# Adaptive-norm block: bidirectional gated recurrence plus attention with gated merge

A Trainium2 kernel in Tile, and a series of changes to it. Each change is traced through the code, then its result is given.

Inside the `st` pool the kernel computes the adaptive scale and shift, writes the modulated tokens into `xH` and `xL` as a high and a low part, and starts the first projections; `mm3` forms each product of two split operands from three matmuls. Eight calls of `pair` process sixteen recurrence heads two at a time, and `weave` interleaves each with the projections for the next pair (the last with those for the merge gates), using `pj` banks for projections and the `ps` tags for everything else. Each pair's result goes to `bH` and `bL`, which `part_a` projects and multiplies by the merge gates in `y`; attention, `part_b` and the final norm follow. PE (and SP inside `st`) keeps the written order under `manual_schedule`, the other engines may be reordered, and a tile waits for a slot of its tag until the earlier tile's accesses are over. The `hp` pool opens when `st` closes and reuses its bytes.

## The inputs

The reference program's inputs, by name, type and shape:

~~~text
x: float32 [1, 256, 2048]
c: float32 [1, 2048]
ctx: float32 [1, 256, 2048]
c_ctx: float32 [2048]
w_ada: float32 [1, 2048, 6144]
b_ada: float32 [1, 6144]
norm_gain: float32 [1, 2048]
w_in: float32 [1, 2048, 19456]
b_merge: float32 [1, 2, 2048]
lb_logits_fwd: float32 [2, 2048]
lb_logits_bwd: float32 [2, 2048]
hgrn_norm_gain: float32 [1, 2048]
w_o_hgrn: float32 [1, 2048, 2048]
sink_logits: float32 [1, 16]
w_o_attn: float32 [1, 2048, 2048]
w_out: float32 [1, 2048, 2048]
final_norm_gain: float32 [2048]
~~~

## The kernel

This version passes the check below. Parts that the changes do not touch are left out, as marked.

~~~python
from contextlib import ExitStack
import concourse.bass as bass
import concourse.tile as tile
from concourse import mybir
from concourse._compat import with_exitstack
F32 = mybir.dt.float32
F32R = mybir.dt.float32r
U8 = mybir.dt.uint8
AF = mybir.ActivationFunctionType
ALU = mybir.AluOpType
PSUM = bass.MemoryType.PSUM
P = 128
D = 2048
T = 256
KT = D // P
HD = 128
EPS = 1e-6
NEG = -3.0e38
PRIO = 100000
C_Q, C_K, C_V, C_G = 0, 2048, 2560, 3072
C_HQ, C_FF, C_FB, C_HI, C_HG = 5120, 7168, 9216, 11264, 13312
C_MA, C_MB = 15360, 17408
K_ID = 0
K_COS = 128
K_SIN = K_COS + 2 * HD
K_TRI = K_SIN + 2 * HD
K_END = K_TRI + 2 * P
LEVELS = (1, 2, 4, 8, 16, 32, 64)
@with_exitstack
def block_kernel(ctx: ExitStack, tc: tile.TileContext, x, c, cx, c_ctx, w_ada, b_ada, norm_gain, w_in,
# ... lines 31 to 33 left out
    def pl(name, bufs=1, **kw):
        return tc.tile_pool(name=name, bufs=bufs, **kw)
# ... lines 36 to 42 left out
    def row_bcast(src, n):
        return bass.AP(src.tensor, src.offset, [[0, P], [1, n]])
    def wload(w, row0, nk, col0, ncol, rp=None):
        raw = (rp or wp).tile([P, 1024], F32, tag="raw", name="raw", bufs=8 if rp else 4)
        rv = raw[:, : len(col0) * nk * ncol].rearrange("p (g k c) -> p g k c", g=len(col0), k=nk)
        for g, co in enumerate(col0):
            nc.sync.dma_start(rv[:, g], w[row0: row0 + nk * P, co: co + ncol].rearrange("(k p) c -> p k c", p=P))
        return raw, rv
    def wchunk(w, row0, nk, col0, ncol):
        cl = col0 if isinstance(col0, tuple) else (col0,)
        raw, rv = wload(w, row0, nk, cl, ncol)
        h = wp.tile([P, 1024], F32R, tag="wh", name="wh", bufs=3)
        lo = wp.tile([P, 1024], F32R, tag="wl", name="wl", bufs=3)
        n = len(cl) * nk * ncol
        with tc.high_priority(PRIO):
            act.activation(h[:, :n], raw[:, :n], AF.Copy)
            dve.tensor_tensor(lo[:, :n], raw[:, :n], h[:, :n].bitcast(F32), op=ALU.subtract)
        parts = [(h[:, g * nk * ncol: (g + 1) * nk * ncol].rearrange("p (k c) -> p k c", k=nk),
                  lo[:, g * nk * ncol: (g + 1) * nk * ncol].rearrange("p (k c) -> p k c", k=nk)) for g in range(len(cl))]
        return parts if isinstance(col0, tuple) else parts[0]
    def mm3(o, s, m, first, last):
        pe.matmul(o, s[0], m[0], start=first, stop=False)
        pe.matmul(o, s[0], m[1], start=False, stop=False)
        pe.matmul(o, s[1], m[0], start=False, stop=last)
    def bank(name="pj"):
        return pj.tile([P, 512], F32, tag="pj", name=name)
    def proj_tok_g(w, col0, src, toks, also=None):
        banks = [bank() for _ in toks]
        for k0 in range(0, KT, 2):
            h, lo = wchunk(w, k0 * P, 2, col0, 512)
            for i, t in enumerate(toks):
                for j in range(2):
                    mm3(banks[i], src(k0 + j, t), (h[:, j, :], lo[:, j, :]), k0 + j == 0, k0 + j == KT - 1)
            if also:
                also(k0)
            yield
        return banks
    def result(g):
        while True:
            try:
                next(g)
            except StopIteration as e:
                return e.value
    def proj_tok(*a):
        return result(proj_tok_g(*a))
    def proj_col_chunk(banks, ch, k0, ntok, nk=4, j0=0):
        h, lo = ch
        for i in range(2):
            cs = slice(i * P, (i + 1) * P)
            for j in range(j0, j0 + nk):
                kt = k0 + j
                mm3(banks[i][:, :ntok], (h[:, j, cs], lo[:, j, cs]), (xH[:, kt, :ntok], xL[:, kt, :ntok]),
                    kt == 0, kt == KT - 1)
    def proj_col_g(w, col0, ntok):
        banks = [bank() for _ in range(2)]
        for k0 in range(0, KT, 4):
            proj_col_chunk(banks, wchunk(w, k0 * P, 4, col0, 256), k0, ntok)
            yield
        return banks
    cs = few.tile([P, K_END], F32, name="cs")
    ident = cs[:, K_ID: K_ID + P]
    mk = pad.tile([P, 8, P], U8, name="mk")
    mhalf = pad.tile([P, 8], F32, name="mhalf")
    pool.memset(mhalf, -0.5)
    xH = base.tile([P, KT, 512], F32R, tag="xH", name="xH")
    xL = base.tile([P, KT, 512], F32R, tag="xL", name="xL")
    cols = pad.tile([P, P], F32, name="cols")
    lbc = pad.tile([P, 4, 16], F32, name="lbc")
    turn = [0]
    def alt():
        turn[0] ^= 1
        return f"al{turn[0] + 1}"
    def rstd_of(ss, n, rs):
        w = ss.shape[1]
        pool.tensor_scalar(rs, ss, 1.0 / n, EPS, op0=ALU.mult, op1=ALU.add)
        pool.tensor_tensor(rs, rs, mhalf[:, :w], op=ALU.pow)
    def x_st(kt, t):
        sl = slice(t * P, (t + 1) * P)
        return xH[:, kt, sl], xL[:, kt, sl]
    def contract(lhs, load, w, rp):
        pa = ps.tile([P, 512], F32, tag="al1", name="pa")
# ... lines 124 to 132 left out
        part = base.tile([P, 512], F32, tag="bb", name="part", bufs=2)
# ... lines 134 to 136 left out
        tq = ps.tile([P, 512], F32, tag="tp", name="tq")
        for q in range(n):
            pe.transpose(tq[:, q * P: (q + 1) * P], part[:, q * P: (q + 1) * P], ident)
        red = rp.tile([P, 4, 2], F32, tag="red", name="red", bufs=2)
# ... lines 141 to 143 left out
        return red[:, :n]
    def gate_chunk(acc, g, k0):
        wr = wload(w_ada, k0 * P, 2, (4096 + 512 * g,), 512)[1][:, 0]
        for j in range(2):
            cc = cg[:, k0 + j: k0 + j + 1]
            if k0 + j == 0:
                dve.tensor_scalar(acc, wr[:, j, :], cc, None, op0=ALU.mult)
            else:
                dve.scalar_tensor_tensor(acc, wr[:, j, :], cc, acc, op0=ALU.mult, op1=ALU.add)
    def gate_end(acc, g):
        tq = ps.tile([P, 512], F32, tag="tp", name="tqg")
        for q in range(4):
            pe.transpose(tq[:, q * P: (q + 1) * P], acc[:, q * P: (q + 1) * P], ident)
        red = pad.tile([P, 4], F32, tag="redg", name="redg")
        dve.tensor_reduce(red, tq.rearrange("p (q k) -> p q k", q=4), mybir.AxisListType.X, ALU.add)
        gv = gcol[:, 4 * g: 4 * g + 4]
        dve.tensor_tensor(gv, red, gv, op=ALU.add)
    cg = pad.tile([P, KT], F32, name="cg")
    gcol = few.tile([P, KT], F32, name="gcol")
    biasF = few.tile([P, 6, 2], F32, name="biasF")
    raw_f = [fp.tile([P, 2, 512], F32, tag=tg, name="rawf", bufs=nb) for tg, nb in (("F0", 2), ("F1", 1), ("F0", 2))]
    with pl("st", reuse_waits="tile") as st:
        cT = st.tile([P, KT, 32], F32, name="cT")
        shT = st.tile([P, KT, 32], F32, name="shT")
        X = st.tile([P, 4, D], F32, name="X")
        rows = st.tile([48, P], F32, name="rows")
        rows2 = st.tile([80, P], F32, name="rows2")
        crow = st.tile([48, P], F32, name="crow")
        rv = lambda a: a.rearrange("(r p) -> r p", p=P)
        with tc.high_priority(3 * PRIO):
# ... lines 174 to 177 left out
            csig = st.tile([32, P], F32, name="csig")
            act.activation(csig, crow[:32], AF.Sigmoid)
            dve.tensor_tensor(crow[:32], csig, crow[:32], op=ALU.mult)
            tp = ps.tile([P, 512], F32, tag="tp", name="tp")
# ... lines 182 to 192 left out
        tp = ps.tile([P, 512], F32, tag="tp", name="tp")
# ... lines 194 to 196 left out
        ssx = st.tile([P, 4], F32, name="ssx")
        ssy = st.tile([P, 4, 4], F32, name="ssy")
        rsx = st.tile([P, 4], F32, name="rsx")
        def turn_x(i):
            for n in range(4):
                junk = base.tile([P, 512], F32, tag="sm", name="junk", bufs=3)
# ... lines 203 to 225 left out
        scl = st.tile([P, KT, 2], F32, name="scl")
        def modulation(s, k, n):
            w = n * P
            def load(kt):
                return [m[0] for m in columns(w_ada, kt, 1024 // w, (s * D + k * P,), w)]
            red = yield from contract(cT, load, w, st)
            bcol = cols[:, 16 * s + k: 16 * s + k + n].unsqueeze(2).to_broadcast([P, n, 2])
            with tc.high_priority(2 * PRIO):
                if s == 0:
                    dve.tensor_tensor(shT[:, k: k + n, 0:2], red, bcol, op=ALU.add)
                else:
                    mv = scl[:, k: k + n, :]
                    dve.tensor_tensor(mv, red, bcol, op=ALU.add)
                    ngc = cols[:, 32 + k: 32 + k + n].unsqueeze(2).to_broadcast([P, n, 2])
                    dve.tensor_tensor(mv, mv, ngc, op=ALU.mult)
        def columns(w, kt, nk, col0, ncol):
            rv_ = wload(w, kt * P, nk, col0, ncol, st)[1]
            return [[rv_[:, g, j, :] for g in range(len(col0))] for j in range(nk)]
        def halves(t):
            return [t[:, i * T: (i + 1) * T].rearrange("p (a t) -> p a t", a=2) for i in range(2)]
        def scaled(kt):
            with tc.high_priority(2 * PRIO):
                for i, (h, lo) in enumerate(zip(halves(xH[:, kt, :]), halves(xL[:, kt, :]))):
                    xv_ = X[:, 2 * i: 2 * i + 2, kt * P: (kt + 1) * P]
                    sc = scl[:, kt, i: i + 1]
                    act.activation(h, xv_, AF.Copy, scale=sc)
                    dve.scalar_tensor_tensor(lo, xv_, sc, h.bitcast(F32), op0=ALU.mult, op1=ALU.subtract)
        def shifted(kt):
            xm = base.tile([P, 512], F32, tag="sm", name="xm", bufs=3)
            with tc.high_priority(2 * PRIO):
                for i, m in enumerate(halves(xm)):
                    xv_ = X[:, 2 * i: 2 * i + 2, kt * P: (kt + 1) * P]
                    dve.tensor_scalar(m, xv_, scl[:, kt, i: i + 1], shT[:, kt, i: i + 1], op0=ALU.mult, op1=ALU.add)
                act.activation(xH[:, kt, :], xm, AF.Copy)
                dve.tensor_tensor(xL[:, kt, :], xm, xH[:, kt, :].bitcast(F32), op=ALU.subtract)
        def bounds():
            tb = ps.tile([P, 512], F32, tag="tp", name="tp")
# ... lines 263 to 265 left out
            lm = st.tile([P, 2, 16], F32, name="lm")
            le = st.tile([P, 2, 2, 16], F32, name="le")
# ... lines 268 to 273 left out
            dve.tensor_tensor(lbc[:, 0:2, :], le[:, :, 0, :], lm, op=ALU.mult)
            dve.tensor_scalar(lbc[:, 2:4, :], lbc[:, 0:2, :], -1.0, 1.0, op0=ALU.mult, op1=ALU.add)
        def first_pieces(first, kts):
            for kt in kts:
                if kt % 2 == 0:
                    chs["p"] = wchunk(w_in, kt * P, 2, (C_FF, C_FB), 256)
                if kt % 4 == 0:
                    chs["q"] = wchunk(w_in, kt * P, 4, C_FF + 256, 256)
                proj_col_chunk(first[0], chs["p"][0], kt - kt % 2, 512, 1, kt % 2)
                yield
                proj_col_chunk(first[1], chs["p"][1], kt - kt % 2, 512, 1, kt % 2)
                yield
                proj_col_chunk(first[2], chs["q"], kt - kt % 4, 512, 1, kt % 4)
                yield
        def shift_bias(cols0, w, q0):
            nk = 1024 // (w * len(cols0))
            def load(kt):
                rv_ = wload(w_in, kt * P, nk, cols0, w, st)[1]
                return [rv_[:, :, j, :] if len(cols0) > 1 else rv_[:, 0, j, :] for j in range(nk)]
            n = w * len(cols0) // P
            red = yield from contract(shT, load, w * len(cols0), st)
            dve.tensor_copy(biasF[:, q0: q0 + n, :], red)
        def take(g, n):
            for _ in range(n):
                next(g, None)
        def then(*gs):
            for g in gs:
                yield from g
                yield
        UNITS = ((0, 2), (2, 4), (6, 4), (10, 4), (14, 2))
        chs = {}
        with tc.manual_schedule(engines={mybir.EngineType.PE, mybir.EngineType.SP}):
            for i in range(4):
                nc.sync.dma_start(X[:, i, :], (x if i < 2 else cx)[(i % 2) * P: (i % 2 + 1) * P, :])
            for i in range(4):
                turn_x(i)
            for _ in modulation(1, *UNITS[0]):
                pass
            first = [(bank(), bank()), (bank(), bank()),
                     tuple(ps.tile([P, 512], F32, tag=tg, name="pf") for tg in ("o", "al2"))]
# ... lines 314 to 319 left out
            for u, (k, n) in enumerate(UNITS):
                for kt in range(k, k + n):
                    scaled(kt)
                after = modulation(1, *UNITS[u + 1]) if u + 1 < len(UNITS) else iter(())
                for i, _ in enumerate(first_pieces(first, range(k, k + n))):
                    for at_, which, steps in plan[u]:
                        if at_ == i:
                            take(after if which else shift, steps)
                take(after, 9)
                if u == 1:
                    bounds()
            take(shift, 99)
            for kt in range(12):
                shifted(kt)
            for b3, dst in zip(first, raw_f):
                for i in range(2):
                    if i:
                        dve.tensor_copy(dst[:, i, :], b3[i])
                    else:
                        act.activation(dst[:, i, :], b3[i], AF.Copy)
            last = modulation(0, 12, 4)
            add = then(shift_bias((C_FF, C_FB), 256, 0), shift_bias((C_FF + 256,), 256, 4))
            hi = proj_tok_g(w_in, C_HI, x_st, range(4))
            for k0, (g_, steps) in zip(range(0, KT, 2), ((last, 4), (last, 1), (last, 9), (add, 0), (add, 4), (add, 1),
                                                         (add, 5), (add, 1))):
                next(hi)
                take(g_, steps)
                if k0 == 4:
                    for kt in range(12, KT):
                        shifted(kt)
            bv0 = result(hi)
            take(add, 99)
            nc.sync.dma_start(cs[:, P:], cst[:, P:])
        mkf = wp.tile([P, 1024], F32, tag="raw", name="mkf", bufs=4)
        nc.sync.dma_start(mkf, msk)
        dve.tensor_copy(mk.rearrange("p a b -> p (a b)"), mkf)
    biases = {}
    def bias_row(row, n, late=None):
        bb = base.tile([P, 512], F32, tag="bb", name="bb", bufs=2)
        if late is not None:
            pool.tensor_copy(bb[:, 0:1], late)
        nc.gpsimd.dma_start(bb, row_bcast(b_merge[row: row + 1, n * 512: (n + 1) * 512], 512))
        return bb
    hp = ctx.enter_context(pl("hg", reuse_waits="tile"))
    bH = hp.tile([P, KT, T], F32R, name="bH")
    bL = hp.tile([P, KT, T], F32R, name="bL")
    zero = few.tile([P, 1], F32, name="zero")
    pool.memset(zero, 0.0)
    zeros = zero.to_broadcast([P, T])
    def forget(banks, d, h0, F, bias=None):
        for i in range(2):
            sg = base.tile([P, 512], F32, tag="sm", name="sg", bufs=3)
            if bias is None:
                act.activation(sg, banks[i], AF.Sigmoid)
            else:
                for r in range(2):
                    ts = slice(r * T, (r + 1) * T)
                    act.activation(sg[:, ts], F[:, i, ts], AF.Sigmoid, bias=biasF[:, bias + i, r: r + 1])
            dve.tensor_scalar(F[:, i, :], sg, lbc[:, 2 + d, h0 + i: h0 + i + 1],
                              lbc[:, d, h0 + i: h0 + i + 1], op0=ALU.mult, op1=ALU.add)
    def pair(g, p, v, vc, gate, F, banks_q):
        h0 = 4 * g + 2 * p
        hs = slice(2 * p * HD, (2 * p + 2) * HD)
        A = hp.tile([P, 4, 512], F32, tag="A", name="A")
        X2 = hp.tile([P, 2048], F32, tag="X2", name="X2")
        E = X2[:, :1024].rearrange("p (d h t) -> p d h t", d=2, h=2)
        qk = hp.tile([P, 2, 512], F32, tag="qk", name="qk")
        qT, ksum = qk[:, 0, :], qk[:, 1, :]
        so = hp.tile([P, 2, 512], F32, tag="so", name="so")
        Kmt = hp.tile([P, 2, 512], F32, tag="Km", name="Kmt")
        def v3(ap):
            return ap.rearrange("p (h t) -> p h t", h=2)
        for i in range(2):
            pool.memset(E[:, 0, i, T - 1: T], 1.0)
            pool.memset(E[:, 1, i, 0:1], 1.0)
            fa = F[0][:, i, T + 1: 512]
            ea = E[:, 0, i, 0: T - 1]
            rev = lambda a: bass.AP(a.tensor, a.offset + T - 2, [list(a.ap[0]), [-1, T - 1]])
            dve.tensor_tensor_scan(rev(ea), rev(fa), zeros[:, : T - 1], 1.0, ALU.mult, ALU.add)
            dve.tensor_tensor_scan(E[:, 1, i, 1:T], F[1][:, i, T: 511], zeros[:, : T - 1], 1.0, ALU.mult, ALU.add)
        for d in range(2):
            dve.scalar_tensor_tensor(E[:, d], F[d][:, :, T:512], -1.0, E[:, d], op0=ALU.add, op1=ALU.mult)
        for d in range(2):
            act.activation(v3(A[:, 3 * d, :]), F[d][:, :, 0:T], AF.Identity, scale=-1.0, bias=1.0)
        for i in range(2):
            sg = base.tile([P, 512], F32, tag="sm", name="sgq", bufs=3)
# ... lines 406 to 408 left out
        dve.tensor_tensor(v3(A[:, 1, :]), v3(qT), F[1][:, :, 0:T], op=ALU.mult)
        dve.tensor_tensor(ksum, A[:, 0, :], A[:, 3, :], op=ALU.add)
        Af = A.rearrange("p a t -> p (a t)")
        pst = list(Af.ap[0])
        def mix(a0, da, t0, nt, b):
            return bass.AP(Af.tensor, Af.offset + a0 * 512 + t0,
                           [pst, [2 * b, nt // (2 * b)], [da * 512 + b, 2], [1, b]])
        kslot = {1: Kmt[:, 0], 2: Kmt[:, 1], 4: qk[:, 0], 8: Kmt[:, 0], 16: Kmt[:, 1], 32: qk[:, 0], 64: Kmt[:, 0]}
        qslot = {2: accT[:, 1], 4: qk[:, 1], 16: accT[:, 1], 32: qk[:, 1]}
        def copies(b):
            dst = lambda a: a.rearrange("p (n two b) -> p n two b", two=2, b=b)
            act.activation(dst(kslot[b]), mix(0, 3, 0, 512, b), AF.Copy)
            if b in qslot:
                act.activation(dst(qslot[b]), mix(1, 1, 0, 512, b), AF.Copy)
        def level(al, z, b):
            for a in range(4):
                for c in range(2):
                    s0 = a * P + 64 * c
                    t0 = s0 if b < 64 else a * P + 64 * (1 - c)
                    o = al[64 * c: 64 * c + 64, z * 256 + a * 64: z * 256 + a * 64 + 64]
                    if b == 0:
                        ky, mv = ksum[:, s0: s0 + 64], qT[:, s0: s0 + 64]
                    elif b in qslot:
                        ky, mv = kslot[b][:, s0: s0 + 64], qslot[b][:, t0: t0 + 64]
                    else:
                        ky = kslot[b][:, s0: s0 + 64]
                        mv = A[:, 2 - c, t0: t0 + 64]
                        if b < 64:
                            o = o.rearrange("p (n two b) -> p n two b", two=2, b=b)
                            mv = mix(1, 1, t0, 64, b)
                    pe.matmul(o, ky, mv, start=True, stop=True, tile_position=(0, 64 * c))
        def keep(al, z, b):
            for c in range(2):
                hf = slice(64 * c, 64 * c + 64)
                tf = hf if b < 64 else slice(64 * (1 - c), 64 * (1 - c) + 64)
                src = al[hf, z * 256: z * 256 + 256].rearrange("p (a b) -> p a b", a=4)
                if b in (0, 64):
                    act.activation(AT[hf, 0:4, tf], src, AF.Copy)
                else:
                    m = mk[hf, LEVELS.index(b), tf].unsqueeze(1).to_broadcast([64, 4, 64])
                    dve.copy_predicated(AT[hf, 0:4, tf], m, src)
        tots = {}
        def grow(b):
            n2 = 512 // (2 * b)
            if b == 1:
                even = [F[d][:, :, 0:T].rearrange("p h (n two) -> p h n two", two=2)[:, :, :, 0] for d in range(2)]
                odd = [F[d][:, :, 0:T].rearrange("p h (n two) -> p h n two", two=2)[:, :, :, 1] for d in range(2)]
            else:
                tv = tots[b].rearrange("p d (n two) -> p d n two", two=2)
                even, odd = tv[:, :, :, 0], tv[:, :, :, 1]
            toff = 1024 - 2 * 512 // b
            Tn = TT[:, toff: toff + 2 * n2].rearrange("p (d n) -> p d n", d=2)
            if b == 1:
                for d in range(2):
                    for a, par, f in ((d, 0, odd[d]), (2 + d, 1, even[d])):
                        av = v3(A[:, a, :]).rearrange("p h (n two) -> p h n two", two=2)[:, :, :, par]
                        dve.tensor_tensor(av, av, f, op=ALU.mult)
                    dve.tensor_tensor(v3(Tn[:, d, :]), even[d], odd[d], op=ALU.mult)
            else:
                for a0, par, f in ((0, 0, odd), (2, 1, even)):
                    av = A[:, a0: a0 + 2, :].rearrange("p a (n two b) -> p a n two b", two=2, b=b)[:, :, :, par, :]
                    if b == 128 and a0 == 0:
                        dve.tensor_tensor(av[:, 1], av[:, 1], f[:, 1].unsqueeze(2).to_broadcast([P, n2, b]),
                                          op=ALU.mult)
                    elif b == 128:
                        dve.tensor_tensor(av[:, 0], av[:, 0], f[:, 0].unsqueeze(2).to_broadcast([P, n2, b]),
                                          op=ALU.mult)
                    else:
                        dve.tensor_tensor(av, av, f.unsqueeze(3).to_broadcast([P, 2, n2, b]), op=ALU.mult)
                if b < 128:
                    dve.tensor_tensor(Tn, even, odd, op=ALU.mult)
            tots[2 * b] = Tn
        AT = X2[:, :1024].rearrange("p (a t) -> p a t", a=8)
        TT = X2[:, 1024:]
        def al_bank():
            return ps.tile([P, 512], F32, tag=alt(), name="al")
        copies(1)
        yield
        wT = X2[:, 1024:].rearrange("p (a s) -> p a s", a=8)
        for d in range(2):
            tw = ps.tile([P, 512], F32, tag="tp", name="tw")
            for i in range(2):
                for s in range(2):
                    pe.transpose(tw[:, (2 * i + s) * P: (2 * i + s + 1) * P], E[:, d, i, s * P: (s + 1) * P], ident)
            act.activation(wT[:, 4 * d: 4 * d + 4, :], tw.rearrange("p (a b) -> p a b", a=4), AF.Copy)
        yield
        S = so[:, 0, :].rearrange("p (d h v) -> p d h v", d=2, h=2)
        sb = ps.tile([P, 512], F32, tag=alt(), name="sb")
        for d in range(2):
            for i in range(2):
                o = sb[:, (2 * d + i) * HD: (2 * d + i + 1) * HD]
                for s in range(2):
                    pe.matmul(o, wT[:, 4 * d + 2 * i + s, :], vc[:, s, (2 * p + i) * HD: (2 * p + i + 1) * HD],
                              start=s == 0, stop=s == 1)
        act.activation(so[:, 0, :], sb, AF.Copy, scale=-1.0)
        a1 = al_bank()
        level(a1, 0, 0)
# ... lines 506 to 509 left out
        for b in (2, 4):
            copies(b)
            grow(b)
        copies(8)
        keep(a1, 0, 0)
        keep(a1, 1, 1)
        yield
        a2, a3 = al_bank(), al_bank()
        level(a2, 0, 2)
        level(a2, 1, 4)
        level(a3, 0, 8)
        for b in (8, 16, 32):
            grow(b)
            copies(2 * b)
        keep(a2, 0, 2)
        keep(a2, 1, 4)
        keep(a3, 0, 8)
        yield
        yield
        a4, a5 = al_bank(), al_bank()
        level(a4, 0, 16)
        level(a4, 1, 32)
        level(a5, 0, 64)
        grow(64)
        keep(a4, 0, 16)
# ... lines 535 to 538 left out
        for i in range(2):
            t0, t1 = slice(i * T, i * T + P), slice(i * T + P, (i + 1) * T)
            pe.matmul(al[:, 2 * i * P: (2 * i + 1) * P], A[:, 0, t0], A[:, 2, t1], start=True, stop=True)
            pe.matmul(al[:, (2 * i + 1) * P: (2 * i + 2) * P], A[:, 3, t1], A[:, 1, t0], start=True, stop=True)
        act.activation(AT[:, 4:8, :], al.rearrange("p (a b) -> p a b", a=4), AF.Copy)
        grow(128)
        yield
        ob = ps.tile([P, 2, 2, HD], F32, tag="o", name="ob")
        for t in range(2):
            tq = slice(t * P, (t + 1) * P)
            for i in range(2):
                o = ob[:, t, i, :]
                hv = slice((2 * p + i) * HD, (2 * p + i + 1) * HD)
                ht = slice(i * T + t * P, i * T + (t + 1) * P)
                pe.matmul(o, AT[:, 2 * i + t, :], v[:, t, hv], start=True, stop=False)
                pe.matmul(o, AT[:, 4 + 2 * i + (1 - t), :], v[:, 1 - t, hv], start=False, stop=False)
                pe.matmul(o, A[:, 2, ht], S[:, 0, i, :], start=False, stop=False)
                pe.matmul(o, A[:, 1, ht], S[:, 1, i, :], start=False, stop=True)
        srs = few.tile([P, 8], F32, tag="ss", name="ss", bufs=2)
        ss, rs = srs[:, :4], srs[:, 4:]
        ot = so[:, 1, :].rearrange("p (t h v) -> p t h v", t=2, h=2)
        for t in range(2):
            for i in range(2):
                act.activation(ot[:, t, i, :], ob[:, t, i, :], AF.Square, accum_out=ss[:, 2 * t + i: 2 * t + i + 1])
        rstd_of(ss, HD, rs)
        for t in range(2):
            for i in range(2):
                dve.scalar_tensor_tensor(ot[:, t, i, :], ob[:, t, i, :], rs[:, 2 * t + i: 2 * t + i + 1],
                                         gate[:, t, (2 * p + i) * HD: (2 * p + i + 1) * HD],
                                         op0=ALU.mult, op1=ALU.mult)
        yield
        yield
        to = ps.tile([P, 2, 2, HD], F32, tag="tp", name="to")
        for i in range(2):
            for t in range(2):
                pe.transpose(to[:, i, t, :], ot[:, t, i, :], ident)
        for i in range(2):
            h = h0 + i
            gc = cols[:, 112 + h: 113 + h]
            tv = to[:, i].rearrange("p t v -> p (t v)")
            act.activation(bH[:, h, :], tv, AF.Copy, scale=gc)
            dve.scalar_tensor_tensor(bL[:, h, :], tv, gc, bH[:, h, :].bitcast(F32), op0=ALU.mult, op1=ALU.subtract)
    def run(g):
        for _ in g:
            pass
    def weave(g, filler, n):
        for _ in g:
            for _ in range(n):
                next(filler, None)
        run(filler)
    def token_values(bv, grp):
        v = hp.tile([P, 2, 512], F32, tag="v", name="v")
        vc = hp.tile([P, 2, 512], F32, tag="vc", name="vc")
        for t in range(4):
            act.activation((v if t < 2 else vc)[:, t % 2, :], bv[t], AF.Copy)
        grp[:] = [v, vc, None]
    def output_gate(bg, grp):
        grp[2] = hp.tile([P, 2, 512], F32, tag="gate", name="gate")
        for t in range(2):
            sg = base.tile([P, 512], F32, tag="sm", name="sgg", bufs=3)
            act.activation(sg, bg[t], AF.Sigmoid)
            dve.tensor_tensor(grp[2][:, t, :], bg[t], sg, op=ALU.mult)
    def inputs(n, grp, res):
        g, p = divmod(n, 2)
        h0 = 2 * n
        F = [raw_f[2] if h0 == 2 and d == 0 else
             fp.tile([P, 2, 512], F32, tag=f"F{d}", name=f"F{d}", bufs=2 - d) for d in range(2)]
        if h0 > 2:
            forget((yield from proj_col_g(w_in, C_FF + h0 * HD, 512)), 0, h0, F[0])
        forget((yield from proj_col_g(w_in, C_FB + h0 * HD, 512)), 1, h0, F[1])
        if p == 0:
            acc = accT[:, 0, :]
            bv = yield from proj_tok_g(w_in, C_HI + 512 * g, x_st, range(4), lambda k0: gate_chunk(acc, g, k0))
            new = [None] * 3
            token_values(bv, new)
            def end(k0):
                if k0 == 2:
                    gate_end(acc, g)
            output_gate((yield from proj_tok_g(w_in, C_HG + 512 * g, x_st, range(2), end)), new)
            grp[:] = new
        res[:] = [F, (yield from proj_col_g(w_in, C_HQ + h0 * HD, T))]
    def merge_inputs():
        for n in range(2):
            bm = yield from proj_tok_g(w_in, C_MA + n * 512, x_st, range(2))
            y[n] = fp.tile([P, 2, 512], F32, tag="F0", name="y", bufs=2)
            merge_gate(bm, n, 0, y[n])
    y = [None] * 4
    def merge_gate(bm, n, row, dst):
        bb = biases.pop((row, n), None)
        if bb is None:
            bb = bias_row(row, n)
        for t in range(2):
            dve.tensor_tensor(dst[:, t, :], bm[t], bb, op=ALU.add)
            act.activation(dst[:, t, :], dst[:, t, :], AF.Sigmoid)
    with tc.manual_schedule(engines={mybir.EngineType.PE}):
        grp, res = [None] * 3, [None] * 2
        accT = fp.tile([P, 2, 512], F32, tag="acc", name="acc")
        token_values(bv0, grp)
        output_gate(proj_tok(w_in, C_HG, x_st, range(2), lambda k0: gate_chunk(accT[:, 0, :], 0, k0)), grp)
        F = raw_f[:2]
        forget(None, 0, 0, F[0], 0)
        forget(None, 1, 0, F[1], 2)
        forget(None, 0, 2, raw_f[2], 4)
        gate_end(accT[:, 0, :], 0)
        res[:] = [F, result(proj_col_g(w_in, C_HQ, T))]
        for n in range(8):
            if n == 7:
                for m in range(2):
                    biases[0, m] = bias_row(0, m, res[0][0][:, 0, 0:1])
            now = pair(n // 2, n % 2, *grp, *res)
            nxt = [list(grp), [None] * 2]
            weave(now, inputs(n + 1, *nxt) if n < 7 else merge_inputs(), 1 if n < 7 else 2)
            grp, res = nxt
    def b_st(kt, t):
        sl = slice(t * P, (t + 1) * P)
        return bH[:, kt, sl], bL[:, kt, sl]
    def part_a(n):
        by = proj_tok(w_oh, n * 512, b_st, range(2))
        for t in range(2):
            dve.tensor_tensor(y[n][:, t, :], by[t], y[n][:, t, :], op=ALU.mult)
    for n in range(2, 4):
        bm = proj_tok(w_in, C_MA + n * 512, x_st, range(2))
        y[n] = (fp.tile([P, 2, 512], F32, tag="F1", name="y") if n == 2 else
                hp.tile([P, 2, 512], F32, tag="vc", name="y"))
        merge_gate(bm, n, 0, y[n])
        if n == 2:
            part_a(0)
    for n in range(1, 4):
        part_a(n)
    XH, XL = xH[:, :, T:], xL[:, :, T:]
    def k_mov(j):
        return XH[:, 2 * j: 2 * j + 2, :], XL[:, 2 * j: 2 * j + 2, :]
    def v_st(kt, j):
        r, co = 8 + 2 * kt + j // 2, (j % 2) * HD
        return XH[:, r, co: co + HD], XL[:, r, co: co + HD]
    def split(dh, dl, src, **kw):
        act.activation(dh, src, AF.Copy, **kw)
        dve.tensor_tensor(dl, src, dh.bitcast(F32), op=ALU.subtract)
    sgb = {}
    Q_TAGS = (("v", "qk"), ("gate", "so"))
    G_TAGS = ((hp, "Km"), (fp, "acc"))
    def gt_tile(j, shape, name):
        po, tg = G_TAGS[j % 2]
        return po.tile(shape, F32, tag=tg, name=name)
    at = hp
    with tc.manual_schedule(engines={mybir.EngineType.PE}):
        sk = few.tile([P, 16], F32, name="sk")
        nc.gpsimd.dma_start(sk, row_bcast(sink, 16))
        def rope(dst, src, t):
            cos = cs[:, K_COS + t * HD: K_COS + (t + 1) * HD].unsqueeze(1).to_broadcast([P, 4, HD])
            dve.tensor_tensor(dst, src.rearrange("p (h d) -> p h d", h=4), cos, op=ALU.mult)
            tmp = base.tile([P, 4, 2, 2, 32], F32, tag="bb", name="rt", bufs=2)
            sv = src.rearrange("p (h a s d) -> p h a s d", h=4, a=2, s=2)
            sn = cs[:, K_SIN + t * HD: K_SIN + (t + 1) * HD].rearrange("p (a s d) -> p a s d", a=2, s=2)
            for s in range(2):
                dve.tensor_tensor(tmp[:, :, :, s, :], sv[:, :, :, 1 - s, :],
                                  sn[:, :, s, :].unsqueeze(1).to_broadcast([P, 4, 2, 32]), op=ALU.mult)
            tf = tmp.rearrange("p h a s d -> p h (a s d)")
            dve.tensor_tensor(dst, dst, tf, op=ALU.add)
        bk = proj_tok(w_in, C_K, x_st, range(4))
        kr = at.tile([P, 4, 4, HD], F32, tag="A", name="kr")
        for t in range(4):
            if t < 2:
                rope(kr[:, t], bk[t], t)
            else:
                act.activation(kr[:, t], bk[t].rearrange("p (h d) -> p h d", h=4), AF.Copy)
        bv = proj_tok(w_in, C_V, x_st, range(4))
        for t in range(4):
            rows = slice(8 + 2 * t, 10 + 2 * t)
            split(XH[:, rows, :], XL[:, rows, :], bv[t].rearrange("p (r c) -> p r c", r=2))
        def keys():
            for t in range(4):
                tk = ps.tile([P, 512], F32, tag="tp", name="tkk")
                for j in range(4):
                    pe.transpose(tk[:, j * P: (j + 1) * P], kr[:, t, j, :], ident)
                dst = [X[:, t // 2: 8: 2, (t % 2) * P: (t % 2 + 1) * P] for X in (XH, XL)]
                split(dst[0], dst[1], tk.rearrange("p (j t) -> p j t", j=4))
                yield
        def group_in(j, st):
            bq = yield from proj_tok_g(w_in, C_Q + 512 * j, x_st, range(2))
            def turn_q(t):
                qr = base.tile([P, 4, HD], F32, tag="bb", name="qr", bufs=2)
                rope(qr, bq[t], t)
                yield
                tk = ps.tile([P, 512], F32, tag="tp", name="tkq")
                for i in range(4):
                    pe.transpose(tk[:, i * P: (i + 1) * P], qr[:, i, :], ident)
                qh, ql = [X[:, t].rearrange("p h t -> p (h t)") for X in st["q"]]
                act.activation(qh, tk, AF.Copy, scale=HD ** -0.5)
                dve.scalar_tensor_tensor(ql, tk, HD ** -0.5, qh.bitcast(F32), op0=ALU.mult, op1=ALU.subtract)
            turning = [turn_q(t) for t in range(2)]
            next(turning[0])
            st["q"] = [at.tile([P, 2, 4, P], F32R, tag=tg, name="qTa") for tg in Q_TAGS[j % 2]]
            st["g"] = gt_tile(j, [P, 4, T], "ga")
            for hf in range(2):
# ... lines 734 to 743 left out
                for i in range(2):
                    sg = base.tile([P, 512], F32, tag="bb", name="sga", bufs=2)
                    act.activation(sg[:, :T], bg[i][:, :T], AF.Sigmoid)
                    dve.tensor_tensor(st["g"][:, 2 * hf + i, :], bg[i][:, :T], sg[:, :T], op=ALU.mult)
        def attend(sts):
            prs, pTs = {}, {}
            def scores(n):
                j, t, i = n // 8, n // 4 % 2, n % 4
                h = 4 * j + i
                sc = ps.tile([P, 512], F32, tag=alt(), name="sc")
# ... lines 754 to 756 left out
                mx = few.tile([P, 4], F32, tag="mx", name="mx", bufs=4)
# ... lines 758 to 760 left out
                pr = base.tile([P, 512], F32, tag="sm", name="pr", bufs=3)
# ... lines 762 to 767 left out
            def turned(n):
                i = n % 4
                if i == 0:
                    pTs[n // 4] = [at.tile([P, 4, 4, P], F32R, tag=tg, name="pT") for tg in ("A", "X2")]
                pT = pTs[n // 4]
                tk = ps.tile([P, 4, P], F32, tag="tp", name="tkp")
                for q in range(4):
                    pe.transpose(tk[:, q, :], prs[n][:, q * P: (q + 1) * P], ident)
                split(pT[0][:, :, i, :], pT[1][:, :, i, :], tk)
            def values(m):
                j, t = m // 2, m % 2
                pT = pTs[m]
                ob = ps.tile([P, 512], F32, tag="o", name="oba")
                for kt in range(4):
                    mm3(ob, v_st(kt, j), [X[:, kt].rearrange("p h t -> p (h t)") for X in pT], kt == 0, kt == 3)
                br = base.tile([P, 4, P], F32, tag="bb", name="br", bufs=2)
                dve.tensor_tensor(br, ob.rearrange("p (h t) -> p h t", h=4), sts[j]["g"][:, :, t * P: (t + 1) * P],
                                  op=ALU.mult)
                hs = slice(4 * j, 4 * j + 4)
                split(bH[:, hs, t * P: (t + 1) * P], bL[:, hs, t * P: (t + 1) * P], br)
# ... lines 788 to 798 left out
        def gates_b(n):
            sgb[n] = yield from proj_tok_g(w_in, C_MB + n * 512, x_st, range(2))
        def fill(sts):
            for j in range(1, 4):
                yield from group_in(j, sts[j])
            yield from gates_b(0)
            sg0 = gt_tile(0, [P, 2, 512], "sgb")
            merge_gate(sgb[0], 0, 1, sg0)
            sgb[0] = sg0
            yield from gates_b(1)
# ... lines 809 to 811 left out
    xv = [at.tile([P, D], F32, tag=tg, name="xv") for tg in ("A", "X2")]
    fg = [at.tile([P, 1024], F32, tag=tg, name="fg") for tg in Q_TAGS[0]]
    gt = [at.tile([P, 1024], F32, tag=tg, name="gt") for tg in Q_TAGS[1]]
# ... lines 815 to 817 left out
    def part_b(n):
        by = proj_tok(w_oa, n * 512, b_st, range(2))
        for t in range(2):
            yt = base.tile([P, 512], F32, tag="sm", name="yt", bufs=3)
            dve.tensor_tensor(yt, by[t], sgb[n][:, t, :], op=ALU.mult)
            dve.tensor_tensor(y[n][:, t, :], y[n][:, t, :], yt, op=ALU.add)
            tk = ps.tile([P, 4, P], F32, tag="tp", name="tky")
            for i in range(4):
                pe.transpose(tk[:, i, :], y[n][:, t, i * P: (i + 1) * P], ident)
            ks = slice(4 * n, 4 * n + 4)
            split(XH[:, ks, t * P: (t + 1) * P], XL[:, ks, t * P: (t + 1) * P], tk)
# ... lines 829 to 836 left out
    def y_st(kt, t):
        sl = slice(t * P, (t + 1) * P)
        return XH[:, kt, sl], XL[:, kt, sl]
    ones = base.tile([P, 512], F32, tag="sm", name="ones", bufs=3)[:, :P]
    pool.memset(ones, 1.0)
    for n in range(4):
        pg = ps.tile([P, 512], F32, tag="o", name="pg")
        dg = base.tile([P, 4, P], F32, tag="bb", name="dgm", bufs=2)
# ... lines 845 to 848 left out
    fin = few.tile([P, 14], F32, name="fin")
    ssf = fin[:, :10].rearrange("p (t n) -> p t n", t=2)
    rsf = fin[:, 10:12]
    def settle(t, bo, c0, width, slot, gain=True):
        cl = slice(c0, c0 + width)
        ch = slice(c0 % 1024, c0 % 1024 + width)
        ht = base.tile([P, 512], F32, tag="bb", name="ht", bufs=2)[:, :width]
        dve.tensor_tensor(ht, bo, gt[c0 // 1024][:, ch], op=ALU.mult)
        dve.tensor_tensor(xv[t][:, cl], xv[t][:, cl], ht, op=ALU.add)
        sq = base.tile([P, 512], F32, tag="sm", name="fsq", bufs=3)[:, :width]
        act.activation(sq, xv[t][:, cl], AF.Square, accum_out=ssf[:, t, slot: slot + 1])
        if gain:
            dve.tensor_tensor(xv[t][:, cl], xv[t][:, cl], fg[c0 // 1024][:, ch], op=ALU.mult)
# ... lines 862 to 920 left out
def kernel(**inputs):
# ... lines 922 to 936 left out
    for name, v in ins.items():
        v = np.ascontiguousarray(v)
        arrays[f"in_{name}_dram"] = v
        args.append(nc.dram_tensor(f"in_{name}_dram", v.shape, mybir.dt.from_np(v.dtype), kind="ExternalInput").ap())
    args.append(nc.dram_tensor("out_0_dram", (T, D), F32, kind="ExternalOutput").ap())
# ... lines 942 to 946 left out
~~~

## The check

Each version is built for the chip and then run in the instruction-level simulator with its race detector on. The run must end, and the outputs must be finite and agree with the reference within bounds. A version can fail by a data race (a PSUM bank conflict among them), a semaphore race, a deadlock, NaN or inf, wrong values, a read of memory that it has not written, or a refusal by the build. The simulator fills memory that was never written with NaN and refuses most reads of bytes that still belong to an earlier tile. Tile gives a tile its slot at its first write; tiles of one tag take their slots in the order in which the code first writes them, while other ready work may be reordered; a deadlock over slots is found when the kernel is built.

## Change 1, to the kernel above

~~~diff
--- before.py
+++ after.py
@@ -385,7 +385,6 @@
         E = X2[:, :1024].rearrange("p (d h t) -> p d h t", d=2, h=2)
         qk = hp.tile([P, 2, 512], F32, tag="qk", name="qk")
         qT, ksum = qk[:, 0, :], qk[:, 1, :]
-        so = hp.tile([P, 2, 512], F32, tag="so", name="so")
         Kmt = hp.tile([P, 2, 512], F32, tag="Km", name="Kmt")
         def v3(ap):
             return ap.rearrange("p (h t) -> p h t", h=2)
@@ -484,6 +483,9 @@
             return ps.tile([P, 512], F32, tag=alt(), name="al")
         copies(1)
         yield
+        for f in done:
+            f()
+        done[:] = []
         wT = X2[:, 1024:].rearrange("p (a s) -> p a s", a=8)
         for d in range(2):
             tw = ps.tile([P, 512], F32, tag="tp", name="tw")
@@ -492,6 +494,7 @@
                     pe.transpose(tw[:, (2 * i + s) * P: (2 * i + s + 1) * P], E[:, d, i, s * P: (s + 1) * P], ident)
             act.activation(wT[:, 4 * d: 4 * d + 4, :], tw.rearrange("p (a b) -> p a b", a=4), AF.Copy)
         yield
+        so = hp.tile([P, 2, 512], F32, tag="so", name="so")
         S = so[:, 0, :].rearrange("p (d h v) -> p d h v", d=2, h=2)
         sb = ps.tile([P, 512], F32, tag=alt(), name="sb")
         for d in range(2):
@@ -513,7 +516,8 @@
         copies(8)
         keep(a1, 0, 0)
         keep(a1, 1, 1)
-        yield
+        for _ in range(3):
+            yield
         a2, a3 = al_bank(), al_bank()
         level(a2, 0, 2)
         level(a2, 1, 4)
@@ -566,18 +570,19 @@
                 dve.scalar_tensor_tensor(ot[:, t, i, :], ob[:, t, i, :], rs[:, 2 * t + i: 2 * t + i + 1],
                                          gate[:, t, (2 * p + i) * HD: (2 * p + i + 1) * HD],
                                          op0=ALU.mult, op1=ALU.mult)
-        yield
-        yield
-        to = ps.tile([P, 2, 2, HD], F32, tag="tp", name="to")
-        for i in range(2):
-            for t in range(2):
-                pe.transpose(to[:, i, t, :], ot[:, t, i, :], ident)
-        for i in range(2):
-            h = h0 + i
-            gc = cols[:, 112 + h: 113 + h]
-            tv = to[:, i].rearrange("p t v -> p (t v)")
-            act.activation(bH[:, h, :], tv, AF.Copy, scale=gc)
-            dve.scalar_tensor_tensor(bL[:, h, :], tv, gc, bH[:, h, :].bitcast(F32), op0=ALU.mult, op1=ALU.subtract)
+        def turned():
+            to = ps.tile([P, 2, 2, HD], F32, tag="tp", name="to")
+            for i in range(2):
+                for t in range(2):
+                    pe.transpose(to[:, i, t, :], ot[:, t, i, :], ident)
+            for i in range(2):
+                h = h0 + i
+                gc = cols[:, 112 + h: 113 + h]
+                tv = to[:, i].rearrange("p t v -> p (t v)")
+                act.activation(bH[:, h, :], tv, AF.Copy, scale=gc)
+                dve.scalar_tensor_tensor(bL[:, h, :], tv, gc, bH[:, h, :].bitcast(F32), op0=ALU.mult, op1=ALU.subtract)
+        done[:] = [turned]
+    done = []
     def run(g):
         for _ in g:
             pass
@@ -618,9 +623,9 @@
             grp[:] = new
         res[:] = [F, (yield from proj_col_g(w_in, C_HQ + h0 * HD, T))]
     def merge_inputs():
-        for n in range(2):
+        for n in range(3):
             bm = yield from proj_tok_g(w_in, C_MA + n * 512, x_st, range(2))
-            y[n] = fp.tile([P, 2, 512], F32, tag="F0", name="y", bufs=2)
+            y[n] = fp.tile([P, 2, 512], F32, tag="F0" if n < 2 else "F1", name="y", bufs=2 if n < 2 else 1)
             merge_gate(bm, n, 0, y[n])
     y = [None] * 4
     def merge_gate(bm, n, row, dst):
@@ -649,6 +654,8 @@
             nxt = [list(grp), [None] * 2]
             weave(now, inputs(n + 1, *nxt) if n < 7 else merge_inputs(), 1 if n < 7 else 2)
             grp, res = nxt
+        for f in done:
+            f()
     def b_st(kt, t):
         sl = slice(t * P, (t + 1) * P)
         return bH[:, kt, sl], bL[:, kt, sl]
@@ -656,13 +663,10 @@
         by = proj_tok(w_oh, n * 512, b_st, range(2))
         for t in range(2):
             dve.tensor_tensor(y[n][:, t, :], by[t], y[n][:, t, :], op=ALU.mult)
-    for n in range(2, 4):
-        bm = proj_tok(w_in, C_MA + n * 512, x_st, range(2))
-        y[n] = (fp.tile([P, 2, 512], F32, tag="F1", name="y") if n == 2 else
-                hp.tile([P, 2, 512], F32, tag="vc", name="y"))
-        merge_gate(bm, n, 0, y[n])
-        if n == 2:
-            part_a(0)
+    part_a(0)
+    bm = proj_tok(w_in, C_MA + 3 * 512, x_st, range(2))
+    y[3] = hp.tile([P, 2, 512], F32, tag="vc", name="y")
+    merge_gate(bm, 3, 0, y[3])
     for n in range(1, 4):
         part_a(n)
     XH, XL = xH[:, :, T:], xL[:, :, T:]
~~~

The change stores each pair's last transposes in `done` as `turned`, called in the next `pair` or after the loop, allocates `so` later, adds yields, and moves the third merge gate into `merge_inputs`. Two things are to be checked: whether every `turned` reads its own pair's `ot` before the next `so` takes that slot, and whether `y[2]` can take the `F1` slot when `merge_gate` writes it.

Each `turned` closes over the `ot` and `h0` of its own generator frame, and `done[:] = [turned]` fills the one list made by `done = []`. The next `pair` calls it after its first yield, ahead of both `tw` tiles. PE keeps the written order, so the four transposes of the old `ot` stand before the new `sb` matmuls. The new `so` is first written by `act.activation(so[:, 0, :], sb, AF.Copy, scale=-1.0)`, which needs `sb`, so the old slot comes free without anything later. The last `turned` runs after the loop, before `part_a(0)`, which completes heads 0 to 15.

`F1` has one slot, held by the last pair's `F[1]`. Its readers are the scans and products at the head of `pair` and then `grow(1)`, which must precede `grow(2)` because that looks up `tots[2]`. `merge_inputs` yields eight times per projection, so `y[2]` is written on step 25. None of those readers waits for it. Its `bias_row` finds a `bb` slot once the gate for `n == 0` has read the first of the two.

Verdict: it passes the check.

Result: the version passed the check.

## Change 2, to the kernel above

~~~diff
--- before.py
+++ after.py
@@ -340,14 +340,21 @@
             last = modulation(0, 12, 4)
             add = then(shift_bias((C_FF, C_FB), 256, 0), shift_bias((C_FF + 256,), 256, 4))
             hi = proj_tok_g(w_in, C_HI, x_st, range(4))
-            for k0, (g_, steps) in zip(range(0, KT, 2), ((last, 4), (last, 1), (last, 9), (add, 0), (add, 4), (add, 1),
-                                                         (add, 5), (add, 1))):
+            for k0, (g_, steps) in zip(range(0, KT, 2), ((last, 4), (last, 1), (last, 9), (add, 0), (add, 0), (add, 4),
+                                                         (add, 1), (add, 0))):
                 next(hi)
                 take(g_, steps)
                 if k0 == 4:
                     for kt in range(12, KT):
                         shifted(kt)
             bv0 = result(hi)
+            take(add, 1)
+            accT = fp.tile([P, 2, 512], F32, tag="acc", name="acc")
+            hg = proj_tok_g(w_in, C_HG, x_st, range(2), lambda k0: gate_chunk(accT[:, 0, :], 0, k0))
+            for k0, steps in zip(range(0, KT, 2), (0, 4, 0, 1, 0, 1, 0, 0)):
+                next(hg)
+                take(add, steps)
+            bg0 = result(hg)
             take(add, 99)
             nc.sync.dma_start(cs[:, P:], cst[:, P:])
         mkf = wp.tile([P, 1024], F32, tag="raw", name="mkf", bufs=4)
@@ -632,9 +639,8 @@
             act.activation(dst[:, t, :], dst[:, t, :], AF.Sigmoid)
     with tc.manual_schedule(engines={mybir.EngineType.PE}):
         grp, res = [None] * 3, [None] * 2
-        accT = fp.tile([P, 2, 512], F32, tag="acc", name="acc")
         token_values(bv0, grp)
-        output_gate(proj_tok(w_in, C_HG, x_st, range(2), lambda k0: gate_chunk(accT[:, 0, :], 0, k0)), grp)
+        output_gate(bg0, grp)
         F = raw_f[:2]
         forget(None, 0, 0, F[0], 0)
         forget(None, 1, 0, F[1], 2)
~~~

The change moves `accT` and the first `C_HG` projection into the `st` block, with `shift_bias` steps spread around it. Two things are to be checked: whether `hg` can get its `pj` banks while `bv0` awaits `token_values`, whose `hp` tiles follow `st`, and `shift_bias` steps stand later on PE, and whether `accT` keeps its sums from the first `gate_chunk` to `gate_end`.

`hi` projects four token blocks, so `bv0` holds four `pj` tiles of 2 KiB. The Trainium skill, page "PSUM — Partial Sum Buffer", gives eight such banks per partition. The tags `al1`, `al2`, `o` and `tp` need one each, which leaves `pj` at most four, all `bv0`'s. Only `token_values(bv0, grp)` reads them, and it writes `v` and `vc`, tiles of `hp` over the bytes of `st`. Of `add`, 4 + 1 steps are taken in the `hi` loop and 1 after it; the remaining `shift_bias` steps stand inside or after the `hg` loop. They read `shT` and load `raw` tiles of `st`.

PE is in manual order. The first `hg` matmul needs a bank and finds none free. The banks wait for the copies into `v` and `vc`, the copies wait for `st` to be released, `st` waits for the remaining `shift_bias` matmuls, and those stand behind the `hg` matmul on PE. The circle is closed.

`accT` is no part of it: no other `acc` tile is written between the first `gate_chunk` and `gate_end`, so its sums would be kept.

Verdict: it deadlocks.

Result: the version deadlocked.

~~~text
DeadlockException: Deadlock detected!
Tile pj_1493 (needed by I-1501, InstMatmult from kernel.py::64) is waiting for a slot of tag 'pj' (without tag= or offset=, a tile's tag is its name) of pool 'pj' (bufs=4); all of that tag's slots are held by pj_1134, pj_1135, pj_1136, pj_1137.
Tile wh_1588 (needed by I-1590, InstActivation from kernel.py::58) is waiting for a slot of tag 'wh' (without tag= or offset=, a tile's tag is its name) of pool 'wp' (bufs=3); all of that tag's slots are held by wh_1497, wh_1519, wh_1566.
Tile raw_1678 (needed by I-1679, InstDMACopy from kernel.py::49) is waiting for a slot of tag 'raw' (without tag= or offset=, a tile's tag is its name) of pool 'wp' (bufs=4); all of that tag's slots are held by raw_1586, raw_1610, raw_1632, raw_1660.
[cut]
~~~

## Change 3, on top of change 1

~~~diff
--- before.py
+++ after.py
@@ -528,8 +528,8 @@
         keep(a2, 0, 2)
         keep(a2, 1, 4)
         keep(a3, 0, 8)
-        yield
-        yield
+        for _ in range(3):
+            yield
         a4, a5 = al_bank(), al_bank()
         level(a4, 0, 16)
         level(a4, 1, 32)
@@ -546,6 +546,7 @@
             pe.matmul(al[:, (2 * i + 1) * P: (2 * i + 2) * P], A[:, 3, t1], A[:, 1, t0], start=True, stop=True)
         act.activation(AT[:, 4:8, :], al.rearrange("p (a b) -> p a b", a=4), AF.Copy)
         grow(128)
+        yield
         yield
         ob = ps.tile([P, 2, 2, HD], F32, tag="o", name="ob")
         for t in range(2):
@@ -595,17 +596,31 @@
         v = hp.tile([P, 2, 512], F32, tag="v", name="v")
         vc = hp.tile([P, 2, 512], F32, tag="vc", name="vc")
         for t in range(4):
-            act.activation((v if t < 2 else vc)[:, t % 2, :], bv[t], AF.Copy)
-        grp[:] = [v, vc, None]
+            to_, from_ = (v if t < 2 else vc)[:, t % 2, :], bv[t]
+            if t % 2:
+                dve.tensor_copy(to_, from_)
+            else:
+                act.activation(to_, from_, AF.Copy)
+        grp[:2] = [v, vc]
     def output_gate(bg, grp):
         grp[2] = hp.tile([P, 2, 512], F32, tag="gate", name="gate")
         for t in range(2):
             sg = base.tile([P, 512], F32, tag="sm", name="sgg", bufs=3)
             act.activation(sg, bg[t], AF.Sigmoid)
             dve.tensor_tensor(grp[2][:, t, :], bg[t], sg, op=ALU.mult)
+    def gates():
+        for g in range(4):
+            for k0 in range(0, KT, 2):
+                gate_chunk(accT[:, 0, :], g, k0)
+                yield
+            gate_end(accT[:, 0, :], g)
+        while True:
+            yield
     def inputs(n, grp, res):
         g, p = divmod(n, 2)
         h0 = 2 * n
+        if n == 1:
+            output_gate((yield from proj_tok_g(w_in, C_HG, x_st, range(2))), grp)
         F = [raw_f[2] if h0 == 2 and d == 0 else
              fp.tile([P, 2, 512], F32, tag=f"F{d}", name=f"F{d}", bufs=2 - d) for d in range(2)]
         if h0 > 2:
~~~

The change adds yields to `pair`, splits `token_values` between two engines, defines `gates`, and has `inputs` project `C_HG` and call `output_gate` when `n == 1`. Two things are to be checked: whether the new `gate` tile can get its slot given the first pair's reads of the earlier one, and whether each `pair` receives a `grp` whose three entries are the right tiles.

`gate` has one slot, held by the first pair's tile until its four `dve.scalar_tensor_tensor` reads after `ob`. The new tile's writes wait for them, and meanwhile the new `C_HG` projection keeps two `pj` banks and its two `sgg` tiles keep two of three `sm` slots. PE still moves. `C_FB` takes the other two banks, and `forget` drains them through the third `sm` slot, because `F[1]` only needs the first pair's reads up to `grow(1)`. `C_HQ` then takes those two banks. Nothing before `ob` on PE needs the new gate, so the four reads happen and the slot comes free.

`pair(n // 2, n % 2, *grp, *res)` binds its tiles at the call, and `nxt` copies the list, so setting `grp[2]` in `inputs(1, ...)` leaves the running pair alone. The second pair gets the same `v` and `vc` and a gate recomputed from the same `C_HG` columns. For even `n`, `token_values` fills `new[:2]` and `output_gate` fills `new[2]` before `grp[:] = new`. `gates` is called nowhere.

Verdict: it passes the check.

Result: the version passed the check.

## Change 4, on top of change 1

~~~diff
--- before.py
+++ after.py
@@ -482,18 +482,19 @@
         def al_bank():
             return ps.tile([P, 512], F32, tag=alt(), name="al")
         copies(1)
-        yield
+        yield 0.5
         for f in done:
             f()
         done[:] = []
+        yield 0.5
         wT = X2[:, 1024:].rearrange("p (a s) -> p a s", a=8)
         for d in range(2):
-            tw = ps.tile([P, 512], F32, tag="tp", name="tw")
+            tw = ps.tile([P, 512], F32, tag=alt(), name="tw")
             for i in range(2):
                 for s in range(2):
                     pe.transpose(tw[:, (2 * i + s) * P: (2 * i + s + 1) * P], E[:, d, i, s * P: (s + 1) * P], ident)
             act.activation(wT[:, 4 * d: 4 * d + 4, :], tw.rearrange("p (a b) -> p a b", a=4), AF.Copy)
-        yield
+        yield 1.0
         so = hp.tile([P, 2, 512], F32, tag="so", name="so")
         S = so[:, 0, :].rearrange("p (d h v) -> p d h v", d=2, h=2)
         sb = ps.tile([P, 512], F32, tag=alt(), name="sb")
@@ -528,8 +529,8 @@
         keep(a2, 0, 2)
         keep(a2, 1, 4)
         keep(a3, 0, 8)
-        yield
-        yield
+        for _ in range(3):
+            yield
         a4, a5 = al_bank(), al_bank()
         level(a4, 0, 16)
         level(a4, 1, 32)
@@ -546,6 +547,7 @@
             pe.matmul(al[:, (2 * i + 1) * P: (2 * i + 2) * P], A[:, 3, t1], A[:, 1, t0], start=True, stop=True)
         act.activation(AT[:, 4:8, :], al.rearrange("p (a b) -> p a b", a=4), AF.Copy)
         grow(128)
+        yield
         yield
         ob = ps.tile([P, 2, 2, HD], F32, tag="o", name="ob")
         for t in range(2):
~~~

The change adds yields to `pair`, gives some of them numeric values, and takes `tw` from `alt()` instead of the `tp` tag. Two things are to be checked: whether `weave`, with its count of filler steps per yield, still orders `inputs` and `merge_inputs` so that every slot can come free, and whether each `al1` or `al2` bank is released before `tw` and `sb` write it.

`weave` discards what `pair` yields: `for _ in g` counts `yield 0.5` as one yield, worth one filler step, or two with `merge_inputs`. `pair` prints eleven yields ahead of `ob`. For an even `n`, `inputs` spends 4 + 4 + 8 steps on `C_FF`, `C_FB` and `C_HI`, so `token_values` comes on step 17, behind the `sb` and `ob` matmuls that free `vc` and `v`. Banks of `forget` go back at the sigmoid into `sg`, without waiting for `F1`. `merge_inputs` writes its gates on steps 9, 17 and 25, into slots whose readers in `pair` end with `grow(1)`.

`alt()` flips `turn[0]` at each call, so the two `tw` tiles take different tags, `sb` takes the first one's and `a1` the second's. Each `tw` is read only by its `act.activation` into `wT`, which needs nothing later on PE; the `sb` matmuls read `wT` in any case. The previous pair's banks were copied into `AT`, which its `ob` matmuls read, and those stand before `tw` on PE. Every bank is released in time.

Verdict: it passes the check.

Result: the version passed the check.

## Change 5, on top of change 1

~~~diff
--- before.py
+++ after.py
@@ -528,8 +528,8 @@
         keep(a2, 0, 2)
         keep(a2, 1, 4)
         keep(a3, 0, 8)
-        yield
-        yield
+        for _ in range(3):
+            yield
         a4, a5 = al_bank(), al_bank()
         level(a4, 0, 16)
         level(a4, 1, 32)
@@ -546,6 +546,7 @@
             pe.matmul(al[:, (2 * i + 1) * P: (2 * i + 2) * P], A[:, 3, t1], A[:, 1, t0], start=True, stop=True)
         act.activation(AT[:, 4:8, :], al.rearrange("p (a b) -> p a b", a=4), AF.Copy)
         grow(128)
+        yield
         yield
         ob = ps.tile([P, 2, 2, HD], F32, tag="o", name="ob")
         for t in range(2):
@@ -654,8 +655,6 @@
             nxt = [list(grp), [None] * 2]
             weave(now, inputs(n + 1, *nxt) if n < 7 else merge_inputs(), 1 if n < 7 else 2)
             grp, res = nxt
-        for f in done:
-            f()
     def b_st(kt, t):
         sl = slice(t * P, (t + 1) * P)
         return bH[:, kt, sl], bL[:, kt, sl]
@@ -663,10 +662,13 @@
         by = proj_tok(w_oh, n * 512, b_st, range(2))
         for t in range(2):
             dve.tensor_tensor(y[n][:, t, :], by[t], y[n][:, t, :], op=ALU.mult)
-    part_a(0)
-    bm = proj_tok(w_in, C_MA + 3 * 512, x_st, range(2))
-    y[3] = hp.tile([P, 2, 512], F32, tag="vc", name="y")
-    merge_gate(bm, 3, 0, y[3])
+    for n in range(2, 4):
+        bm = proj_tok(w_in, C_MA + n * 512, x_st, range(2))
+        y[n] = (fp.tile([P, 2, 512], F32, tag="F1", name="y") if n == 2 else
+                hp.tile([P, 2, 512], F32, tag="vc", name="y"))
+        merge_gate(bm, n, 0, y[n])
+        if n == 2:
+            part_a(0)
     for n in range(1, 4):
         part_a(n)
     XH, XL = xH[:, :, T:], xL[:, :, T:]
~~~

The change adds yields to `pair`, removes the loop over `done` after the last pair, and again computes `y[2]` after the weave while `merge_inputs` still runs three times. Two things are to be checked: whether the second `y[2]` can take the `F1` slot from the first, and whether `bH` and `bL` hold the last pair's heads when `part_a` reads them.

`merge_inputs` still runs for `n` in `range(3)`, so it writes a first `y[2]` in `F1`, and the later loop writes a second one under the same tag. The first tile is touched only by the add and the in-place sigmoid of its `merge_gate`; `y[2]` is then rebound and nothing reads the first tile again. Its single slot comes free after that sigmoid, and the second `y[2]` takes it. The work is done twice with the same values.

Each `turned` but the last is called by the next `pair`, after that pair's first yield. Pairs 0 to 6 are served this way, which stores heads 0 to 13. The last pair has `g` 3 and `p` 1, hence `h0` 14; its `turned` sits in `done` and no line after the `weave` loop calls it. `bH[:, 14]` and `bH[:, 15]` and the same rows of `bL` are not written before `part_a`.

`part_a(0)` walks `k0` from 0 to 14, and its eighth chunk passes `bH[:, 14, 0:128]` to `mm3`. Those bytes of `hp` were last a tile of `st`, so the matmul reads memory this tile has not written. On a chip two heads would be garbage.

Verdict: it reads memory that it has not written, or goes out of bounds.

Result: the version read memory that it had not written, or went out of bounds.

~~~text
RuntimeError: Attempt to read data for sbuf tensor bH_1534 (id: 223) accessed memory that's potentially conflicting with
  - X_95 (line 168, id: 21)
~~~
